# A change to a kernel

A Trainium2 kernel in raw Bass. Each change is traced through the code before it is run; then its result is given, and at the end why.

## The inputs

From the reference program:

~~~python
D_MODEL = 2048
BATCH = 1
SEQ = 256
DEPTH = 1
NSA_HEADS = 16
NSA_GROUPS = 4
NSA_HEADS_PER_GROUP = NSA_HEADS // NSA_GROUPS
NSA_HEAD_DIM = 64
NSA_ROPE_DIM = NSA_HEAD_DIM // 4
CMP_BLOCK = 32
CMP_STRIDE = 16
CMP_HIDDEN = 256
SEL_BLOCK = 64
SEL_TOPK = 16
WINDOW = 512
N_NSA_BRANCHES = 3
MLA_HEADS = 16
MLA_Q_RANK = 512
MLA_KV_RANK = 256
MLA_NOPE_DIM = 64
MLA_ROPE_DIM = 32
MLA_V_DIM = 64
PEER_HEADS = 8
PEER_N_KEYS = 128
PEER_N_EXPERTS = PEER_N_KEYS * PEER_N_KEYS
PEER_QUERY_DIM = 256
PEER_TOPK = 16
PEER_TOKEN_BLOCK = 128
N_BRANCHES = 2
ROPE_THETA = 500000.0
NORM_EPS = 1e-6
Q_BLOCK = 128
SEL_Q_BLOCK = 32
NEG_INF = -1e30
FORCE_BONUS = 1e4
IN_SIZES = (NSA_HEADS * NSA_HEAD_DIM,
            N_NSA_BRANCHES * 2 * NSA_GROUPS * NSA_HEAD_DIM,
            N_NSA_BRANCHES * NSA_HEADS,
            MLA_Q_RANK,
            MLA_KV_RANK,
            MLA_ROPE_DIM,
            N_BRANCHES * D_MODEL)
IN_COLS = sum(IN_SIZES)
~~~

The reference program's inputs, by name, type and shape:

~~~text
x: float32 [1, 256, 2048]
c: float32 [1, 2048]
positions: int32 [1, 256]
ada_w: float32 [1, 2048, 12288]
ada_b: float32 [1, 12288]
attn_pre_g: float32 [1, 2048]
attn_post_g: float32 [1, 2048]
w_in: float32 [1, 2048, 7504]
cmp_pe: float32 [1, 2, 32, 64]
cmp_w1: float32 [1, 2, 2048, 256]
cmp_b1: float32 [1, 2, 256]
cmp_w2: float32 [1, 2, 256, 64]
mla_q_norm_g: float32 [1, 512]
mla_w_q_up: float32 [1, 512, 1536]
mla_kv_norm_g: float32 [1, 256]
mla_w_kv_up: float32 [1, 256, 2048]
w_branch_nsa: float32 [1, 1024, 2048]
w_branch_mla: float32 [1, 1024, 2048]
w_out: float32 [1, 2048, 2048]
ffn_pre_g: float32 [1, 2048]
ffn_post_g: float32 [1, 2048]
peer_w_q: float32 [1, 2048, 2048]
peer_sub_keys: float32 [1, 8, 2, 128, 128]
peer_u: float32 [1, 16384, 2048]
peer_v: float32 [1, 16384, 2048]
~~~

## The kernel

This version passes the check below. Parts that the changes do not touch are left out, as marked.

~~~python
from contextlib import ExitStack
import numpy as np
import concourse.bass as bass
from concourse import mybir
ALU = mybir.AluOpType
ACT = mybir.ActivationFunctionType
AX_X = mybir.AxisListType.X
F32 = mybir.dt.float32
F32R = mybir.dt.float32r
I32 = mybir.dt.int32
U32 = mybir.dt.uint32
P = 128
D = 2048
SEQ = 256
NT = SEQ // P
KD = D // P
NC = 512
HEADS, GROUPS, HD = 16, 4, 64
# ... lines 19 to 21 left out
CB, CS, CH = 32, 16, 256
NCMP = (SEQ - CB) // CS + 1
# ... lines 24 to 40 left out
WSLOTS = 8
# ... lines 42 to 65 left out
def build(nc, x, c, positions, ada_w, ada_b, attn_pre_g, attn_post_g, w_in, cmp_pe, cmp_w1, cmp_b1, cmp_w2,
# ... lines 67 to 76 left out
    w1_v = cmp_w1.rearrange("l s (j p) n -> p (l s) j n", p=P)
    u_tab = peer_u.rearrange("l e d -> (l e) d")
    v_tab = peer_v.rearrange("l e d -> (l e) d")
    with ExitStack() as ctx:
        def sem(name):
            return ctx.enter_context(nc.semaphore(name))
        KW = 256
        AR, WR, PR, GR, ER, FR, ACCR, IR, SR, TR = 16, 32, 27, 32, 32, 32, 8, 8, 6, 4
# ... lines 85 to 90 left out
        o_g = o_p + PR * KW
        o_e = o_g + GR * KW
# ... lines 93 to 97 left out
        def at(off, *dims):
            n = int(np.prod(dims))
            v = arena[:, off:off + n]
            names = ["a", "b", "c", "d", "e"][:len(dims)]
            if len(dims) > 1:
                v = v.rearrange("p (" + " ".join(names) + ") -> p " + " ".join(names), **dict(zip(names, dims)))
            return v
        def split_at(name, off, *dims, dt=F32R):
            return nc.alloc_sbuf_tensor_at(name, [P, *dims], dt, offset=arena_at + 4 * off)
        hT = at(o_a, KD, SEQ)
        wring = at(o_w, WSLOTS, 2, NC)
        w1ring = at(o_w, WSLOTS, 4, CH)
        proj = at(o_p, NT, GM0)
        gates = at(o_g, NT, 2, D)
        x_tok = at(o_g, NT, D)
        X0 = at(o_g + 16 * KW, NT, D)
        ada_ring = at(o_e, ADA_SLOTS, D)
        mod_const = at(o_f, 3, KD)
        mod_cols = at(o_f + KW, 2, KD)
        acc = at(o_c, D)
# ... lines 118 to 122 left out
        k2dup = at(o_f + 8 * KW, 2, NT, GROUPS, 2, HD)
        KT2 = at(o_f + 16 * KW, 2, GROUPS, SEQ)
# ... lines 125 to 131 stand in the diff
        Pc = at(o_g + 18 * KW, NT, HEADS, 32)
        w2k = at(o_g + 22 * KW, 2, 2, HD)
        w2v = at(o_g + 23 * KW, 2, HD)
        lat_junk = at(o_g + 24 * KW, MQ)
        krst = at(o_g + 31 * KW, NT, MD)
# ... lines 137 to 151 left out
        wide = at(o_w, WSLOTS, 2 * NC)
        wide2 = at(o_p, W2SLOTS, 2 * NC)
        merged = [at(o_a, D), at(o_e + 24 * KW, D)]
        mergedT = [at(o_a + 8 * KW, KD, P), at(o_f + 16 * KW, KD, P)]
        y, h2T = merged, mergedT
        X = [at(o_g, D), at(o_g + 16 * KW, D)]
        h2 = [at(o_g + 8 * KW, D), at(o_g + 24 * KW, D)]
        gate_a_row = [at(o_c, D), at(o_f + 24 * KW, D)]
        scale_f_row, shift_f_row = at(o_e, D), at(o_e + 8 * KW, D)
        ys = at(o_f + 8 * KW, D)
# ... lines 162 to 168 left out
        ada_late = at(o_p + 19 * KW, D)
        scores = [at(o_i, PH, 2 * NK), at(o_e + 24 * KW, PH, 2 * NK)]
        gate_f_row = at(o_f + 8 * KW, D)
# ... lines 172 to 179 left out
        Urow0 = [at(o, D) for o in early_u]
        Vrow0 = [at(o, D) for o in early_v]
# ... lines 182 to 184 left out
        Urow = [at(o, D) for o in slots_u]
        slot_sem = [5, 6, 7] + [(first_free + i) % RING0 for i in range(RING0)]
        sem_base = [16 * len(range(i, PH * TOPK, RING0)) if i < RING0 else 0 for i in slot_sem]
        Vrow = [at(o, D) for o in slots_v]
        def sb(name, shape, dt=F32):
            return ctx.enter_context(nc.sbuf_tensor(name, shape, dt))
        ident = sb("ident", [P, P])
        ones = sb("ones", [P, P])
        causal = sb("causal", [P, 2 * P])
        cmask = sb("cmask", [P, NT, NCMP])
        cmask01 = sb("cmask01", [P, NT, NCMP])
# ... lines 196 to 199 left out
        pos_f = sb("pos_f", [P, NT])
        ccol = sb("ccol", [P, KD])
# ... lines 202 to 209 stand in the diff
        smax = sb("smax", [P, 2, 2])
        nmax = sb("nmax", [P, 2, 2])
# ... lines 212 to 214 left out
        ysq = sb("ysq", [P, NT, D // NC])
# ... lines 216 to 236 left out
        PS = ctx.enter_context(nc.psum_tensor("PS", [P, 8, 512], F32))
        dve_done, pool_done = sem("dve_done"), sem("pool_done")
        dve_passed, pool_passed = sem("dve_passed"), sem("pool_passed")
        x_in, small_in, rows_in, consts = sem("x_in"), sem("small_in"), sem("rows_in"), sem("consts")
# ... lines 241 to 243 left out
        mod_ready, mod_stored = sem("mod_ready"), sem("mod_stored")
        w_landed = [sem(f"w_landed{i}") for i in range(WSLOTS)]
        w_used = sem("w_used")
# ... lines 247 to 255 left out
        part_out, cmpcols_ready = sem("part_out"), sem("cmpcols_ready")
        kt2_in, kt2_ready, cmpx_ready = sem("kt2_in"), sem("kt2_ready"), sem("cmpx_ready")
        cmph_ready, cmprep_ready, cmpkv_in, cmpkv_ready = (
            sem("cmph_ready"), sem("cmprep_ready"), sem("cmpkv_in"), sem("cmpkv_ready"))
# ... lines 260 to 291 left out
        out_ready, out_stored = sem("out_ready"), sem("out_stored")
        MAIN = (2, 3, 4, 0, 1, 5)
# ... lines 294 to 300 stand in the diff
            early = s if q == len(STEPS) - 1 else s // 2
            FIRST += [(q, WIDE45, k0 + k) for k in range(s)] + [(q, WIDE23, k0 + k) for k in range(early)]
# ... lines 303 to 308 left out
        TAIL = GM0 - TAIL0
        W_C3, W_C4, W_CMP, W_G0 = 40, 48, 56, 64
# ... lines 311 to 316 left out
        def w2_landed(i):
            return 16 * (len(range(i % W2SLOTS, W_BR + MIX, WSLOTS)) + i // W2SLOTS + 1)
        def gate_tile(c_):
            return W_G0 + 8 * c_ if c_ < 6 else W_G5 + 8 * (c_ - 6)
# ... lines 321 to 354 left out
        def ada_slot(r):
            if r < KD:
                return r % 4, 16 * (KD + r // 4 + 1)
            if r < ADA_NSA:
                return r % 2, 16 * (KD + KD // 4 + (r - KD) // 2 + 1)
            i, (k, s) = 16 * (KD + KD // 4), divmod(r - ADA_NSA, 3)
            return s, i + 16 * (k + 1 + ((ADA_NSA - KD) // 2 if s < 2 else 0))
        def ada_place(r):
            return ada_late if r >= ADA_NSA and ada_slot(r)[0] == 2 else ada_ring[:, ada_slot(r)[0], :]
        block = ctx.enter_context(nc.Block())
        @block.sync
        def _(sp):
            for t in range(NT):
                sp.dma_start(X0[:, t, :], x_v[:, t, :]).then_inc(x_in, 16)
            def load(m, src, cols=NC):
                if m >= WSLOTS:
                    sp.wait_ge(w_used, m - WSLOTS + 1)
                sp.dma_start(wring[:, m % WSLOTS, :, 0:cols], src).then_inc(w_landed[m % WSLOTS], 16)
# ... lines 373 to 375 left out
            for m, (q, kind, k) in enumerate(FIRST):
# ... lines 377 to 379 left out
                else:
                    if m >= WSLOTS:
                        sp.wait_ge(w_used, m - WSLOTS + 1)
                    c0 = (MAIN[0] if kind == WIDE23 else MAIN[2]) * NC
                    sp.dma_start(wide[:, m % WSLOTS, :], win_v[:, k, c0:c0 + 2 * NC]).then_inc(w_landed[m % WSLOTS], 16)
            load_chunk(W_C3, MAIN[3] * NC)
            load_chunk(W_C4, MAIN[4] * NC)
            for k in range(8):
# ... lines 388 to 394 stand in the diff
                for k in range(2):
                    load(W_QUP + 2 * n + k, qup_v[:, 2 * k:2 * k + 2, n * NC:(n + 1) * NC])
            for n in range(CH_KVUP):
                load(W_KVUP + n, kvup_v[:, 0:2, n * NC:(n + 1) * NC])
            for c_ in range(6, CH_GATE):
                load_chunk(gate_tile(c_), GM0 + GATES[c_] * NC)
            def mix_src(i):
                stage, half, k = i // 32, i // 16 % 2, i % 16
                cols = slice(half * 2 * NC, (half + 1) * 2 * NC)
# ... lines 404 to 406 left out
            def mod_row(dst, k, landed):
                sp.dma_start(dst, mod_dram[k, :].partition_broadcast(P)).then_inc(landed, 16)
            for i in range(MIX):
                m = W_BR + i
                sp.wait_ge(w_used, m - WSLOTS + 1)
                if QUERIES <= i < QUERIES + NARROW:
                    n, k = (i - QUERIES) // 8, 2 * ((i - QUERIES) % 8)
                    sp.dma_start(wring[:, m % WSLOTS, :, :], wpq_v[:, k:k + 2, n * NC:(n + 1) * NC]).then_inc(
                        w_landed[m % WSLOTS], 16)
                else:
                    sp.dma_start(wide[:, m % WSLOTS, :], mix_src(i)).then_inc(w_landed[m % WSLOTS], 16)
# ... lines 418 to 434 left out
            for i in range(MIX):
                if i >= W2SLOTS:
                    sp.wait_ge(w2_used, i - W2SLOTS + 1)
                sp.dma_start(wide2[:, i % W2SLOTS, :], mix_src(i)).then_inc(w_landed[i % W2SLOTS], 16)
# ... lines 439 to 447 left out
            sp.wait_ge(out_stored, 16 * (1 + D // NC))
        @block.gpsimd
        def _(pool):
# ... lines 451 to 461 left out
            def ada_row(r):
# ... lines 463 to 470 left out
                pool.dma_start(ada_place(r), ada_v[:, j, seg * D:(seg + 1) * D]).then_inc(
                    ada_in[ada_slot(r)[0]], 16)
            ada_first(0)
            pool.memset(ident[:, :], 0.0).then_inc(pool_done, 1)
# ... lines 475 to 480 left out
            pool.affine_select(out=ident[:, :], in_=ident[:, :], compare_op=ALU.not_equal, fill=1.0, base=0,
# ... lines 482 to 484 left out
            for t in range(NT):
                pool.affine_select(out=cmask[:, t, :], in_=cmask[:, t, :], compare_op=ALU.is_ge, fill=NEG,
                                   base=t * P - CB + 1, pattern=[[-CS, NCMP]], channel_multiplier=1).then_inc(consts, 1)
                pool.affine_select(out=cmask01[:, t, :], in_=cmask01[:, t, :], compare_op=ALU.is_ge, fill=0.0,
                                   base=t * P - CB + 1, pattern=[[-CS, NCMP]], channel_multiplier=1).then_inc(consts, 1)
# ... lines 490 to 493 left out
            def twice(dst, src, ready):
                for copy in range(2):
                    pool.tensor_copy(dst[:, :, copy, :], src.rearrange("p (g d) -> p g d", g=GROUPS)).then_inc(ready, 1)
# ... lines 497 to 512 left out
            pool.wait_ge(cmpx_ready, 2)
            for t in range(NT):
                for b in range(2):
                    v0 = KV0 + ((b + 1) * 2 + 1) * GROUPS * HD
# ... lines 517 to 523 stand in the diff
            pool.wait_ge(kT_dve, 2)
            pool.wait_ge(vkeep_ready, 4)
            pool.wait_ge(cmpkv_ready, 2)
# ... lines 527 to 530 left out
            for odd in range(2):
                half = slice(HD * odd, HD * odd + HD)
# ... lines 533 to 536 left out
            for j in range(4):
                rows32, odd = slice(32 * j, 32 * j + 32), j % 2
# ... lines 539 to 567 left out
            def v_row0(i):
                if i >= RING0:
                    pool.wait_ge(v0_free, i - RING0 + 1)
                else:
                    pool.wait_ge(w_used, W_BR + MIX - 6 + 2 * min(i, 3))
# ... lines 573 to 603 left out
            for k in range(POOL_GATED):
                cols = slice(k * NC, (k + 1) * NC)
# ... lines 606 to 608 left out
        def _(act):
            with nc.allow_non_contiguous_dma("a few hundred words"):
                act.dma_start(ccol[:, :], c.rearrange("o (p j) -> (o p) j", p=P)).then_inc(c_in, 16)
# ... lines 612 to 620 stand in the diff
            def root(n, col, cnt):
                act.wait_ge(msq_ready, n)
                nc.scalar.activation(rstd[:, col:col + cnt], msq[:, col:col + cnt], ACT.Sqrt).then_inc(root_ready, 1)
# ... lines 624 to 626 left out
            for t in range(NT):
                ins = nc.scalar.activation(x_tok[:, t, :], X0[:, t, :], ACT.Square, scale=float(D) ** -0.5,
# ... lines 629 to 631 left out
            nc.scalar.activation(rstd[:, RMS_X:RMS_X + NT], msq[:, RMS_X:RMS_X + NT], ACT.Sqrt, bias=eps[:, 0:1]).then_inc(
# ... lines 633 to 636 left out
            for n, (q, t) in enumerate(TURNS):
                act.wait_ge(tr_done, n + 1)
# ... lines 639 to 646 stand in the diff
                    d = dst(t)
                    ins = nc.scalar.copy(d, PS[:, ((n % 2) * 2 if bank is None else bank) + t, 0:d.shape[-1]])
# ... lines 649 to 652 left out
            def gate_chunk_out(c_):
                act.wait_ge(w_used, gate_tile(c_) + 8)
                for t in range(NT):
                    ins = nc.scalar.copy(gates_v[:, t, GATES[c_] * NC:(GATES[c_] + 1) * NC], PS[:, 6 + t, :])
                ins.then_inc(gate_out, 1)
            def mod_store(k):
                act.wait_ge(mod_ready, k + 1)
                act.dma_start(mod_dram[k, :].rearrange("(k n) -> k n", k=4), mod_sb[k:P:32, :]).then_inc(mod_stored, 16)
            def part_copy(q, kind):
                act.wait_ge(w_used, first_done(q, kind))
                cols = slice(0, NC) if kind == WIDE45 else slice(NC, NC + TAIL)
                for t in range(NT):
                    dst = partial[(q - 1) % PARTS][:, t, cols] if q else proj[:, t, G0 + cols.start:G0 + cols.stop]
                    ins = nc.scalar.copy(dst, PS[:, 6 + t, 0:cols.stop - cols.start])
# ... lines 667 to 674 left out
            act.dma_start(qg_row, mla_q_norm_g[0, :].partition_broadcast(P)).then_inc(rows_in, 16)
            act.dma_start(kvg_row, mla_kv_norm_g[0, :].partition_broadcast(P)).then_inc(rows_in, 16)
            w2_v = cmp_w2.rearrange("l s (h p) d -> p (l s) h d", p=P)
# ... lines 678 to 683 stand in the diff
                              ada_b[0, (2 + k) * D:(3 + k) * D].rearrange("(k n) -> k n", k=4)).then_inc(modrow_in, 16)
            for k, gain in ((0, attn_post_g), (2, ffn_pre_g), (3, ffn_post_g)):
# ... lines 686 to 690 left out
            for b in range(4):
                act.wait_ge(kt2_in, b + 1)
                nc.scalar.copy(KT2[HD:P, b // 2, 2 * (b % 2):2 * (b % 2) + 2, 0:SEQ - 1],
# ... lines 694 to 705 stand in the diff
                nc.scalar.copy(kT[:, j // 2, 2 * (j % 2):2 * (j % 2) + 2, :].rearrange("p g t -> p (g t)"),
                               PS[:, (6, 7, 4, 5)[j], :]).then_inc(kT_act, 1)
                if j == 0:
                    chunk_out(5, gate_tile(0) + 8, lambda t: gates_v[:, t, 0:NC], pj_out, 2)
            for j in (0, 2):
                act.wait_ge(qT_in, j + 1)
                nc.scalar.copy(qT[:, :, 2 * j:2 * j + 2, :].rearrange("p t a c -> p t (a c)"),
# ... lines 713 to 719 left out
            chunk_out(7, gate_tile(1) + 8, lambda t: gates_v[:, t, GATES[1] * NC:(GATES[1] + 1) * NC], pj_out, 0)
            act.wait_ge(lat_in, 1)
            nc.scalar.copy(cqT[:, :, 0:P], PS[:, 6, :].rearrange("p (a b) -> p a b", b=P)).then_inc(lat_act, 1)
            act.wait_ge(lat_in, 3)
            nc.scalar.copy(ckvT.rearrange("p j t -> p (j t)"), PS[:, 2, :]).then_inc(lat_act, 1)
            act.wait_ge(pct_in, 1)
            nc.scalar.copy(PcT[:, :, 0:2, :].rearrange("p t g c -> p t (g c)"),
                           PS[:, 4, :].rearrange("p (t n) -> p t n", t=NT)).then_inc(pct_act, 1)
            def softmax_exp(t, n):
                r, K = n % 2, (t + 1) * P
                act.wait_ge(nmax_ready, t * UNITS + n + 1)
                for hh in range(2):
                    part = s_prob[t][:, r, hh * K:(hh + 1) * K]
                    ins = nc.scalar.activation(part, part, ACT.Exp, bias=nmax[:, r, hh:hh + 1],
# ... lines 734 to 736 left out
            def probs_out(t, n):
# ... lines 738 to 741 left out
                nc.scalar.copy(probT[t][:, n % 2, :], PS[:, 6 if t else 2, 0:2 * (t + 1) * P]).then_inc(pt_out, 1)
            def out_out(t, q):
                act.wait_ge(weighed, t * UNITS + (4 * (q + 1) if q < GROUPS else NSA_UNITS + q - GROUPS + 1))
                if q < GROUPS:
                    for hh in range(2):
                        ins = nc.scalar.copy(oT[t][:, 2 * q + hh, :], PS[:, 5 + 2 * hh if t else 3 + hh, 0:P])
                else:
                    ins = nc.scalar.copy(oT[t][:, PAIRS + q - GROUPS, :], PS[:, 5 if t else 3 + q % 2, 0:P])
# ... lines 750 to 774 left out
            for r in range(2):
                nc.scalar.copy(mT[MN:MD, r, P:3 * P], PS[MN:MD, 5, 0:SEQ]).then_inc(kr_out, 1)
# ... lines 777 to 793 left out
            def used(t, i):
                act.wait_ge(w2_used if t else w_used, i if t else W_BR + i)
            def gates_sigmoid(c_):
                for t in range(NT):
                    for b in range(2):
                        part = gates[:, t, b, c_ * NC:(c_ + 1) * NC]
                        nc.scalar.activation(part, part, ACT.Sigmoid).then_inc(gate_sig, 1)
# ... lines 801 to 804 left out
            def keys_out(b):
                act.wait_ge(sk_tr, b + 1)
                nc.scalar.copy(skT[:, 4 * b:4 * b + 4, :], PS[:, b, :].rearrange("p (a b) -> p a b", b=P)).then_inc(sk_out, 1)
# ... lines 808 to 825 left out
            def queries_out(t, n):
# ... lines 827 to 829 left out
                nc.scalar.copy(qry, PS[:, 4 + n, :]).then_inc(q_nat, 1)
            def queries_turned(t, n):
# ... lines 832 to 834 left out
                nc.scalar.copy(qryT, PS[:, 4 + n // 2 * 2, :].rearrange("p (k t) -> p k t", t=P)).then_inc(q_out, 1)
# ... lines 836 to 839 left out
            def fetch(src):
                nc.scalar.copy(sst.rearrange("p s n -> p (s n)"), src).then_inc(sst_ready, 1)
# ... lines 842 to 922 left out
            def diags(cols):
                for e in cols:
                    nc.scalar.activation(diag[e % 8], ident[:, :], ACT.Copy, scale=coef[:, e:e + 1]).then_inc(diag_ready, 1)
            for s in range(SLOTS):
# ... lines 927 to 944 left out
                if s % BATCH == BATCH - 1 and u < PH:
                    cols = slice(b % 4 * BATCH, b % 4 * BATCH + BATCH)
                    act.wait_ge(u0_free, (b + 1) * BATCH)
                    nc.scalar.activation(act_g[:, cols], dots[:, cols], ACT.Gelu_apprx_tanh).then_inc(gelu_ready, 1)
# ... lines 949 to 960 left out
            def unit(r, first=False, last=False):
# ... lines 962 to 966 left out
                for b in range(TOPK // BATCH):
                    cols = slice(b * BATCH, (b + 1) * BATCH)
                    act.wait_ge(u_free, r * TOPK + (b + 1) * BATCH)
                    nc.scalar.activation(act_g[:, cols], dots[:, cols], ACT.Gelu_apprx_tanh).then_inc(gelu_ready, 1)
# ... lines 971 to 990 left out
        def _(pe):
            def tile_ready(m):
                pe.wait_ge(w_landed[m % WSLOTS], 16 * (m // WSLOTS + 1))
            def products(bank, m, w, k, lhs, ktiles, cols=NC):
                kk = 2 * w + k
                for t in range(NT):
                    ins = nc.tensor.matmul(PS[:, bank + t, 0:cols], lhs[:, kk, t * P:(t + 1) * P],
                                           wring[:, m % WSLOTS, k, 0:cols], start=(kk == 0), stop=(kk == ktiles - 1))
                return ins
            def chunk(bank, m, lhs, ktiles, cols=NC, part=None):
                for w in part or range(ktiles // 2):
                    tile_ready(m + w)
                    for k in range(2):
                        ins = products(bank, m + w, w, k, lhs, ktiles, cols)
                    ins.then_inc(w_used, 1)
            def column_sums(k):
                pe.wait_ge(ada_used, ROW0 + KD * (k + 1))
                if k:
                    pe.wait_ge(mod_ready, k)
                for n in range(4):
                    ins = nc.tensor.matmul(PS[32 * n:32 * n + 32, MOD_BANK[k], :], ones[:, 0:32], acc[:, n * NC:(n + 1) * NC],
# ... lines 1012 to 1015 left out
            for n, (q, t) in enumerate(TURNS):
                pe.wait_ge(xn_ready, t + 1)
                for k in range(4):
                    ins = nc.tensor.transpose(PS[:, n, k * P:(k + 1) * P], x_tok[:, t, (4 * q + k) * P:(4 * q + k + 1) * P],
# ... lines 1020 to 1027 stand in the diff
                pe.wait_ge(ada_used, 2 * (kq + s))
                if q:
                    pe.wait_ge(part_out, 2 * q)
# ... lines 1031 to 1036 left out
            for q, (kq, s) in enumerate(STEPS):
                for m, (_, kind, k0) in enumerate(FIRST):
# ... lines 1039 to 1043 left out
                    tile_ready(m)
# ... lines 1045 to 1048 left out
                    for t in range(NT):
                        for i in range(2):
                            kk, cols = (k0 + i, TAIL) if kind == TAILS else (k0, NC)
                            bank, k1, k2 = ((6, kq, kq + s) if kind == TAILS or kind == WIDE45 and i else
                                            (4 if kind == WIDE45 else 2 * i, 0, KD))
                            ins = nc.tensor.matmul(PS[:, bank + t, 0:cols], hT[:, kk, t * P:(t + 1) * P],
                                                   wring[:, m % WSLOTS, i, 0:cols], start=(kk == k1), stop=(kk == k2 - 1))
                        if t == 1:
                            ins.then_inc(w_used, 1)
# ... lines 1058 to 1060 left out
            chunk(2, W_C3, hT, KD)
            pe.wait_ge(kdup_ready, 8)
            pe.wait_ge(cmpcols_ready, 1)
            pe.wait_ge(pj_out, 3)
            pe.wait_ge(part_out, 2 * len(STEPS))
            for b in range(4):
                for k in range(4):
                    g, t = 2 * (b % 2) + k // 2, k % 2
                    ins = nc.tensor.transpose(PS[:, 4 + b, k * P:(k + 1) * P],
                                              kdup[:, b // 2, t, g, :, :].rearrange("p a d -> p (a d)"), ident[:, :])
                ins.then_inc(kt2_in, 1)
# ... lines 1072 to 1096 stand in the diff
                for h in range(2):
                    ins = nc.tensor.matmul(PS[:, 5, g * HD:(g + 1) * HD],
                                           cmpHrep[:, h, g, :, :].rearrange("p a b -> p (a b)"), w2v[:, h, :],
                                           start=(h == 0), stop=(h == 1))
            ins.then_inc(cmpkv_in, 1)
            pe.wait_ge(kdup_ready, 16)
            for j in range(4):
                if j == 2:
                    chunk(2, gate_tile(0), hT, KD, part=range(4, 8))
                    pe.wait_ge(cmpkv_ready, 2)
                for k in range(4):
                    g, t = 2 * (j % 2) + k // 2, k % 2
                    ins = nc.tensor.transpose(PS[:, (6, 7, 4, 5)[j], k * P:(k + 1) * P],
                                              k2dup[:, j // 2, t, g, :, :].rearrange("p a d -> p (a d)"), ident[:, :])
# ... lines 1111 to 1113 left out
            for j in range(4):
# ... lines 1115 to 1117 left out
                for k in range(4):
                    t, pair = k // 2, 2 * j + k % 2
                    ins = nc.tensor.transpose(PS[:, (6, 7, 4, 5)[j], k * P:(k + 1) * P],
                                              proj[:, t, Q0 + pair * P:Q0 + (pair + 1) * P], ident[:, :])
                ins.then_inc(qT_in, 1)
                if j % 2:
                    chunk(0, gate_tile(1), hT, KD, part=range(j - 1, j + 1))
# ... lines 1125 to 1132 left out
            chunk(0, gate_tile(1), hT, KD, part=range(4, 8))
            pe.wait_ge(lat_ready, 1)
            for t in range(NT):
                for k in range(4):
                    ins = nc.tensor.transpose(PS[:, 6 + t, k * P:(k + 1) * P],
                                              proj[:, t, CQ0 + k * P:CQ0 + (k + 1) * P], ident[:, :])
                ins.then_inc(lat_in, 1)
            pe.wait_ge(pj_out, 6)
            for k in range(2):
                for t in range(NT):
                    ins = nc.tensor.transpose(PS[:, 2, (2 * k + t) * P:(2 * k + t + 1) * P],
                                              proj[:, t, CKV0 + k * P:CKV0 + (k + 1) * P], ident[:, :])
# ... lines 1145 to 1152 left out
            def gate_products(c_, w, k):
# ... lines 1154 to 1157 left out
                if k == 1:
                    ins.then_inc(w_used, 1)
# ... lines 1160 to 1266 left out
            for k in range(CH_QUP + CH_KVUP):
# ... lines 1268 to 1271 left out
                if k < CH_QUP:
                    chunk(2 * (k % 2), W_QUP + 2 * k, cqT, 4)
                else:
                    chunk(2 * (k % 2), W_KVUP + k - CH_QUP, ckvT, 2)
            pe.wait_ge(krst_ready, 1)
            pe.wait_ge(mod_ready, 3)
            for t in range(NT):
                ins = nc.tensor.transpose(PS[0:MD, 5, t * P:(t + 1) * P], krst[:, t, :], ident[:, :])
# ... lines 1280 to 1305 left out
            def turn_merged(t, c_):
                pe.wait_ge(merged_ready, 4 * t + c_ + 1)
                for k in range(4):
                    ins = nc.tensor.transpose(PS[:, 6 + c_ % 2, k * P:(k + 1) * P],
                                              merged[t][:, (4 * c_ + k) * P:(4 * c_ + k + 1) * P], ident[:, :])
# ... lines 1311 to 1316 stand in the diff
            def turn_queries(t, n):
                pe.wait_ge(q_nat, 4 * t + n + 1)
                if n % 2:
                    pe.wait_ge(sc_out, 4 * t + n)
                for k in range(4):
                    ins = nc.tensor.transpose(PS[:, 4 + n // 2 * 2, k * P:(k + 1) * P], qry[:, k * P:(k + 1) * P], ident[:, :])
# ... lines 1323 to 1334 left out
            def row_across(k, n, bank):
                return nc.tensor.matmul(PS[:, bank, :], ident[0:16, 4 * k + n:4 * k + n + 1].to_broadcast([16, P]),
# ... lines 1337 to 1348 left out
            def tile_of(t, i):
                if t == 0:
                    tile_ready(W_BR + i)
                    return wide[:, (W_BR + i) % WSLOTS, :]
                pe.wait_ge(w_landed[i % W2SLOTS], w2_landed(i))
                return wide2[:, i % W2SLOTS, :]
            def mix(t, i):
# ... lines 1356 to 1365 left out
                if t == 0 and QUERIES <= i < QUERIES + NARROW:
# ... lines 1367 to 1372 left out
                    for j in range(2):
                        ins = nc.tensor.matmul(PS[:, 4 + n, :], h2T[0][:, 2 * w + j, :], wring[:, (W_BR + i) % WSLOTS, j, :],
                                               start=(w + j == 0), stop=(2 * w + j == 15))
                    ins.then_inc(w_used, 1)
# ... lines 1377 to 1390 left out
                used = w2_used if t else w_used
# ... lines 1392 to 1408 left out
            def shift_first(g):
                nc.tensor.matmul(PS[:, 4 + g, :].rearrange("p (a b) -> p a b", b=P), shift_k[0:4, g, :],
                                 ident[0:4, 0:4].unsqueeze(2).to_broadcast([4, 4, P]), start=True, stop=False)
# ... lines 1412 to 1417 left out
            def turn_h2(g):
                for k in range(4):
                    ins = nc.tensor.transpose(PS[:, 4 + g, k * P:(k + 1) * P],
                                              h2[1][:, (4 * g + k) * P:(4 * g + k + 1) * P], ident[:, :])
# ... lines 1422 to 1428 stand in the diff
            pe.wait_ge(shift_in, 32)
            for g in range(4):
# ... lines 1431 to 1504 left out
        def _(dve):
# ... lines 1506 to 1522 left out
            def modulate(q):
                if q == 0:
                    dve.wait_ge(cmpcols_ready, 1)
                    dve.wait_ge(tr_out, len(TURNS))
                k0, s = STEPS[q]
                cols, c0 = slice(k0, k0 + s), 2 * k0
                dve.wait_ge(ada_cols, q + 1)
                ch.did(v.tensor_tensor(mod_cols[:, 0, cols], PS[:, 6, c0:c0 + s], mod_const[:, 0, cols], ALU.add))
                link(v.tensor_tensor(mod_cols[:, 1, cols], PS[:, 6, c0 + s:c0 + 2 * s], mod_const[:, 1, cols], ALU.add))
                link(v.scalar_tensor_tensor(out=mod_cols[:, 1, cols], in0=mod_cols[:, 1, cols], scalar=1.0,
                                            in1=mod_const[:, 2, cols], op0=ALU.add, op1=ALU.mult))
                for k in range(k0, k0 + s):
                    v.tensor_scalar(hT[:, k, :], hT[:, k, :], mod_cols[:, 1, k:k + 1], mod_cols[:, 0, k:k + 1],
# ... lines 1536 to 1539 left out
            for n, (q, j0, rows_) in enumerate(ADA_FIRST):
                part, wid = first_acc(q), 2 * STEPS[q][1] * P
# ... lines 1542 to 1545 left out
                for k in range(rows_):
                    j, w = j0 + k, ada_ring[:, n % ADA_SLOTS, k * wid:(k + 1) * wid]
                    if j:
# ... lines 1549 to 1552 left out
                        ins = v.scalar_tensor_tensor(out=part, in0=w, scalar=csil[:, j:j + 1], in1=part,
                                                     op0=ALU.mult, op1=ALU.add)
                    else:
                        ins = v.tensor_scalar(part, w, csil[:, j:j + 1], None, ALU.mult)
# ... lines 1557 to 1564 left out
            def reduced(r, k):
# ... lines 1566 to 1568 left out
                for part in PI_PARTS:
                    link(v.scalar_tensor_tensor(out=ang[:, r, :], in0=ang[:, 2, :], scalar=-part, in1=ang[:, r, :],
                                                op0=ALU.mult, op1=ALU.add))
            for k in range(16):
# ... lines 1573 to 1579 stand in the diff
            link(ins)
            reduced(0, 0)
            link(v.tensor_scalar(ang[:, 1, :], ang[:, 0, :], float(np.pi / 2), None, ALU.add))
# ... lines 1583 to 1607 left out
            def rope(c0, heads, done):
                for t in range(NT):
                    src = proj[:, t, c0:c0 + heads * HD].rearrange("p (h d) -> p h d", d=HD)
                    sin = sincos[:, 0, t, 0:16:2].unsqueeze(1).to_broadcast([P, heads, H8])
                    cos = sincos[:, 1, t, 0:16:2].unsqueeze(1).to_broadcast([P, heads, H8])
                    ins = rotate(src[:, :, 0:H8], src[:, :, H8:NROPE], [ropeT[:, k, t, 0:heads, :] for k in range(4)], sin, cos)
                    link(ins) if t == 0 else ins.then_inc(done, 1)
            def mod_out(k):
# ... lines 1616 to 1619 left out
                link(v.tensor_tensor(mod_sb, PS[:, MOD_BANK[k], :], mod_bias, ALU.add))
                v.scalar_tensor_tensor(out=mod_sb, in0=mod_sb, scalar=1.0 if k == 2 else 0.0, in1=mod_gain,
                                       op0=ALU.add, op1=ALU.mult).then_inc(mod_ready, 1)
# ... lines 1623 to 1646 left out
            dve.wait_ge(cmpcols_ready, 1)
            for s in range(2):
                for hi in range(2):
                    raw = KT2[:, s, :, :].rearrange("p g (b l) -> p l g b", l=CS)[:, 0:CS:2, :, hi:hi + NCMP]
                    pe_c = cmp_cols[:, s * 16 + hi * 8:s * 16 + hi * 8 + 8]
                    pe_c = pe_c.unsqueeze(2).unsqueeze(3).to_broadcast([P, 8, GROUPS, NCMP])
                    ins = v.tensor_tensor(cmpX[:, s, hi * 8:hi * 8 + 8, :].rearrange("p l (g b) -> p l g b", g=GROUPS),
                                          raw, pe_c, ALU.add)
                ins.then_inc(cmpx_ready, 1)
# ... lines 1656 to 1658 left out
                ada_row(r)
            mod_out(0)
# ... lines 1661 to 1683 stand in the diff
                dve.wait_ge(kT_in, j + 1)
                v.tensor_copy(kT[:, j // 2, 2 * (j % 2):2 * (j % 2) + 2, :].rearrange("p g t -> p (g t)"),
                              PS[:, (6, 7, 4, 5)[j], :]).then_inc(kT_dve, 1)
            for r in range(KD + 6, ADA_NSA):
                ada_row(r)
            for j in (1, 3):
# ... lines 1690 to 1696 stand in the diff
            v.memset(krst, 0.0)
            link(rotate(kr[:, :, 0:H16], kr[:, :, H16:MROPE], tmp, sincos[:, 0, :, :], sincos[:, 1, :, :]))
# ... lines 1699 to 1705 left out
            cm = cmask[:, :, :].unsqueeze(2).to_broadcast([P, NT, HEADS, NCMP])
            cps = PS[:, 4, :].rearrange("p (t h b) -> p t h b", t=NT, h=HEADS)[:, :, :, 0:NCMP]
            link(v.tensor_tensor(csc4, cps, cm, ALU.add))
            link(v.tensor_reduce(cstat[:, 0, :], csc, AX_X, ALU.max))
            v.tensor_tensor(csc, csc, cstat[:, 0, :].unsqueeze(2).to_broadcast([P, NT * HEADS, NCMP]),
# ... lines 1711 to 1725 left out
            link(v.tensor_tensor(csc, csc, cstat[:, 3, :].unsqueeze(2).to_broadcast([P, NT * HEADS, NCMP]), ALU.mult))
            cm01 = cmask01[:, :, :].unsqueeze(2).to_broadcast([P, NT, HEADS, NCMP])
            v.tensor_tensor(Pc[:, :, :, 0:NCMP], csc4, cm01, ALU.mult).then_inc(cprob_ready, 1)
# ... lines 1729 to 1747 left out
            def normalise(t, n):
# ... lines 1749 to 1755 left out
                for hh in range(2):
                    part = s_prob[t][:, r, hh * K:(hh + 1) * K]
# ... lines 1758 to 1784 left out
            def used(t, i):
                dve.wait_ge(w2_used if t else w_used, i if t else W_BR + i)
# ... lines 1787 to 1850 left out
            v.tensor_scalar(diag_r, ident[:, :], stat[:, 7:8], None, ALU.mult).then_inc(diag_made, 1)
# ... lines 1852 to 1914 left out
            def finish(t):
                dve.wait_ge(row_out, 4)
                if t:
# ... lines 1918 to 1921 left out
                    dve.wait_ge(y_sum, D // NC)
# ... lines 1923 to 2055 left out
~~~

## The check

Each version is built for the chip and then run in the instruction-level simulator with its race detector on. The run must end, and the outputs must be finite and agree with the reference within bounds. A version can fail by a data race, a semaphore race, a deadlock, NaN or inf, wrong values, a read of memory that it has not written, or a refusal by the build. The simulator fills memory that was never written with NaN and refuses most reads of bytes that still belong to an earlier tile. The race detector takes semaphore waits and drains, with what follows from them, as order. Queue order serves between TensorE's matmuls and transposes, except in the row-tile case below; on another engine it does not order a compute instruction's write after an earlier compute instruction's read, whatever the distance. It also counts as data races, when nothing orders them, two engines on one PSUM bank and 32-partition quadrant, reads included; two matmuls from different row tiles of one tiling mode into one bank and quadrant; and two Pool instructions in which different Q7 cores both read or both write the same 16 partitions, the cores being counted from each operand's start partition. A wait on an engine's compute instruction covers its earlier compute instructions. Most reads of SBUF or PSUM bytes last written under another tensor's name are refused, padding included.

## Change 1, to the kernel above

~~~diff
--- before.py
+++ after.py
@@ -125,7 +125,9 @@
         cmpX = at(o_f + 24 * KW, 2, CB // 2, GROUPS * NCMP)
         ropeT = at(o_g + 2 * KW, 4, NT, HEADS, 8)
         cmpHrep = at(o_g + 6 * KW, 2, GROUPS, 4, 32)
-        cmpH = at(o_g + 10 * KW, 2, 2, GROUPS * NCMP)
+        cmpH = at(o_g + 10 * KW, 2, GROUPS * NCMP)
+        cmpB = at(o_g + 26 * KW, CH)
+        cmpN = at(o_g + 27 * KW, CH)
         qg_row = at(o_g + 11 * KW, MQ)
         kvg_row = at(o_g + 13 * KW, MKV)
         csc = at(o_g + 14 * KW, NT * HEADS, NCMP)
@@ -202,8 +204,8 @@
         csil = sb("csil", [P, KD])
         msq = sb("msq", [P, 16])
         rstd = sb("rstd", [P, 16])
-        cmp_rows = sb("cmp_rows", [36 + 3 * KD, P])
-        cmp_cols = sb("cmp_cols", [P, 36])
+        cmp_rows = sb("cmp_rows", [32 + 3 * KD, P])
+        cmp_cols = sb("cmp_cols", [P, 32])
         gnsa = sb("gnsa", [P, NT, 3 * HEADS])
         cstat = sb("cstat", [P, 4, NT * HEADS])
         sums, stat = cstat[:, 0, 0:12].rearrange("p (a b) -> p a b", a=3), cstat[:, 1, 0:8]
@@ -294,7 +296,7 @@
         QTRS = D // NC
         STEPS = tuple((k, 2) for k in range(0, KD, 2))
         PARTS = 4
-        MOD_BANK, ADA_NSA = (3, 5, 5, 5), 2 * KD - 8
+        MOD_BANK, ADA_NSA = (3, 5, 5, 0), 2 * KD - 8
         WIDE45, WIDE23, TAILS = range(3)
         FIRST = []
         for q, (k0, s) in enumerate(STEPS):
@@ -388,7 +390,7 @@
                 m = W_CMP + k
                 sp.wait_ge(w_used, m - WSLOTS + 1)
                 sp.dma_start(w1ring[:, m % WSLOTS, :, :],
-                             w1_v[:, k // 4, 4 * (k % 4):4 * (k % 4) + 4, :]).then_inc(w_landed[m % WSLOTS], 16)
+                             w1_v[:, k % 2, 4 * (k // 2):4 * (k // 2) + 4, :]).then_inc(w_landed[m % WSLOTS], 16)
             for c_ in range(6):
                 load_chunk(gate_tile(c_), GM0 + GATES[c_] * NC)
             for n in range(CH_QUP):
@@ -517,7 +519,7 @@
                     pool.tensor_copy(v_keep[:, t, b, :], proj[:, t, v0:v0 + GROUPS * HD]).then_inc(vkeep_ready, 1)
             for r in range(KD, KD + 8):
                 ada_row(r)
-            pool.wait_ge(cmph_ready, 2)
+            pool.wait_ge(cmph_ready, 3)
             ch.did(pool.memset(vz, 0.0))
             ch.did(pool.memset(vcz, 0.0))
             pool.wait_ge(kT_act, 2)
@@ -612,9 +614,8 @@
             with nc.allow_non_contiguous_dma("a few hundred words"):
                 act.dma_start(pos_i[:, :], positions.rearrange("o (t p) -> p (o t)", p=P)).then_inc(small_in, 16)
             act.dma_start(cmp_rows[0:32, :], cmp_pe.rearrange("l s (i e) d -> (l s i) (e d)", e=2)).then_inc(small_in, 16)
-            act.dma_start(cmp_rows[32:36, :], cmp_b1.rearrange("l s (h n) -> (l s h) n", n=P)).then_inc(small_in, 16)
-            act.dma_start(cmp_rows[36:36 + 2 * KD, :], ada_b[0, 0:2 * D].rearrange("(k n) -> k n", n=P)).then_inc(small_in, 16)
-            act.dma_start(cmp_rows[36 + 2 * KD:36 + 3 * KD, :],
+            act.dma_start(cmp_rows[32:32 + 2 * KD, :], ada_b[0, 0:2 * D].rearrange("(k n) -> k n", n=P)).then_inc(small_in, 16)
+            act.dma_start(cmp_rows[32 + 2 * KD:32 + 3 * KD, :],
                           attn_pre_g.rearrange("l (k n) -> (l k) n", n=P)).then_inc(small_in, 16)
             act.wait_ge(c_in, 16)
             nc.scalar.activation(csil[:, :], ccol[:, :], ACT.Silu).then_inc(silu_ready, 1)
@@ -639,8 +640,8 @@
                 nc.scalar.copy(hT[:, 4 * q:4 * q + 4, t * P:(t + 1) * P],
                                PS[:, n, :].rearrange("p (a b) -> p a b", b=P)).then_inc(tr_out, 1)
             act.wait_ge(tr_done, len(TURNS) + 1)
-            nc.scalar.copy(mod_const.rearrange("p a b -> p (a b)"), PS[:, 7, 36:36 + 3 * KD])
-            nc.scalar.copy(cmp_cols[:, :], PS[:, 7, 0:36]).then_inc(cmpcols_ready, 1)
+            nc.scalar.copy(mod_const.rearrange("p a b -> p (a b)"), PS[:, 7, 32:32 + 3 * KD])
+            nc.scalar.copy(cmp_cols[:, :], PS[:, 7, 0:32]).then_inc(cmpcols_ready, 1)
             def chunk_out(n, used, dst, out_sem, bank=None):
                 act.wait_ge(w_used, used)
                 for t in range(NT):
@@ -678,6 +679,8 @@
             for copy in range(2):
                 act.dma_start(w2k[:, :, copy, :], w2_v[:, 0, :, :]).then_inc(rows_in, 16)
             act.dma_start(w2v, w2_v[:, 1, :, :]).then_inc(rows_in, 16)
+            for s in range(2):
+                act.dma_start(cmpB[64 * s:64 * s + 64, :], cmp_b1[0, s, :].partition_broadcast(64)).then_inc(rows_in, 16)
             act.wait_ge(rows_set, 2)
             for k in range(4):
                 act.dma_start(mod_bias[k:P:32, :],
@@ -694,12 +697,12 @@
                                PS[HD:P, 4 + b, :].rearrange("p (g t) -> p g t", g=2)[:, :, 1:SEQ]).then_inc(kt2_ready, 1)
             main_out(4, W_C4 + 8)
             for s in range(2):
-                act.wait_ge(w_used, W_CMP + 4 * (s + 1))
-                for h in range(2):
-                    ins = nc.scalar.activation(cmpH[:, s, h, :], PS[:, 4 + 2 * s + h, 0:GROUPS * NCMP], ACT.Gelu_apprx_tanh,
-                                               bias=cmp_cols[:, 32 + 2 * s + h:33 + 2 * s + h])
-                ins.then_inc(cmph_ready, 1)
+                act.wait_ge(cmpx_ready, 2 + s + 1)
+                part = cmpN[64 * s:64 * s + GROUPS * NCMP, :]
+                nc.scalar.activation(part, part, ACT.Gelu_apprx_tanh).then_inc(cmph_ready, 1)
             mod_store(0)
+            act.wait_ge(cmpkv_in, 1)
+            nc.scalar.copy(cmpH, PS[:, 6, 0:2 * P].rearrange("p (h n) -> p h n", h=2)[:, :, 0:GROUPS * NCMP]).then_inc(cmph_ready, 1)
             act.wait_ge(ada_used, ROW0 + KD)
             for j in (0, 2):
                 act.wait_ge(kT_in, j + 1)
@@ -1020,8 +1023,8 @@
                                               ident[:, :])
                 ins.then_inc(tr_done, 1)
             pe.wait_ge(tr_out, len(TURNS))
-            pe.wait_ge(small_in, 16 * 5)
-            rows_n = 36 + 3 * KD
+            pe.wait_ge(small_in, 16 * 4)
+            rows_n = 32 + 3 * KD
             nc.tensor.transpose(PS[:, 7, 0:rows_n], cmp_rows[:, :], ident[0:rows_n, 0:rows_n]).then_inc(tr_done, 1)
             def modulation_sums(q):
                 kq, s = STEPS[q]
@@ -1072,25 +1075,33 @@
             chunk(0, W_C4, hT, KD)
             pe.wait_ge(pj_out, 4)
             column_sums(0)
-            for k in range(8):
-                s = k // 4
-                if k % 4 == 0:
-                    pe.wait_ge(cmpx_ready, s + 1)
-                tile_ready(W_CMP + k)
+            pe.wait_ge(cmpx_ready, 2)
+            for j4 in range(4):
+                for s in range(2):
+                    tile_ready(W_CMP + 2 * j4 + s)
                 for kk in range(4):
-                    j = 4 * (k % 4) + kk
-                    for h in range(2):
-                        ins = nc.tensor.matmul(PS[:, 4 + 2 * s + h, 0:GROUPS * NCMP],
-                                               w1ring[:, (W_CMP + k) % WSLOTS, kk, h * P:(h + 1) * P],
-                                               cmpX[:, s, j, :], start=(j == 0), stop=(j == CB // 2 - 1))
-                ins.then_inc(w_used, 1)
+                    j = 4 * j4 + kk
+                    for s in range(2):
+                        ins = nc.tensor.matmul(PS[64 * s:64 * s + GROUPS * NCMP, 4, 0:CH], cmpX[:, s, j, :],
+                                               w1ring[:, (W_CMP + 2 * j4 + s) % WSLOTS, kk, :],
+                                               start=(j == 0), stop=(j == CB // 2 - 1))
+                        if kk == 3:
+                            ins.then_inc(w_used, 1)
             pe.wait_ge(mod_ready, 1)
-            chunk(2, gate_tile(0), hT, KD, part=range(4))
-            pe.wait_ge(rows_in, 16 * 5)
+            chunk(2, gate_tile(0), hT, KD, part=range(2))
             pe.wait_ge(cmph_ready, 2)
             for h in range(2):
+                for s in range(2):
+                    rows60 = slice(64 * s, 64 * s + GROUPS * NCMP)
+                    ins = nc.tensor.transpose(PS[:, 6 + s, h * P:h * P + GROUPS * NCMP],
+                                              cmpN[rows60, h * P:(h + 1) * P], ident[rows60, rows60])
+            ins.then_inc(cmpkv_in, 1)
+            chunk(2, gate_tile(0), hT, KD, part=range(2, 4))
+            pe.wait_ge(rows_in, 16 * 7)
+            pe.wait_ge(cmph_ready, 3)
+            for h in range(2):
                 ins = nc.tensor.matmul(PS[:, 4, 0:GROUPS * NCMP], w2k[:, h, :, :].rearrange("p a d -> p (a d)"),
-                                       cmpH[:, 0, h, :], start=(h == 0), stop=(h == 1))
+                                       cmpH[:, h, :], start=(h == 0), stop=(h == 1))
             ins.then_inc(cmpkv_in, 1)
             pe.wait_ge(cmprep_ready, 2)
             for g in range(GROUPS):
@@ -1311,6 +1322,8 @@
                 ins.then_inc(mtr_in, 1)
             def turn_keys(b):
                 pe.wait_ge(sk_in, 16)
+                if b == 0:
+                    pe.wait_ge(mod_ready, 4)
                 for k in range(4):
                     ins = nc.tensor.transpose(PS[:, b, k * P:(k + 1) * P], sk_raw[:, 4 * b + k, :], ident[:, :])
                 ins.then_inc(sk_tr, 1)
@@ -1422,7 +1435,6 @@
                 ins.then_inc(h2tr_in, 1)
             pe.wait_ge(o_out, OUTS)
             pe.wait_ge(gate_out, 6)
-            pe.wait_ge(mod_ready, 4)
             for i in range(64):
                 mix(0, i)
             pe.wait_ge(sk_out, 4)
@@ -1573,7 +1585,7 @@
                 f = float(np.float32(500000.0) ** np.float32(-k * (2.0 / MROPE)))
                 ins = v.memset(freq[:, k:k + 1], f)
             link(ins)
-            dve.wait_ge(small_in, 16 * 5)
+            dve.wait_ge(small_in, 16 * 4)
             link(v.tensor_copy(pos_f[:, :], pos_i[:, :]))
             for t in range(NT):
                 ins = v.tensor_scalar(ang[:, 0, t * 16:(t + 1) * 16], freq[:, :], pos_f[:, t:t + 1], None, ALU.mult)
@@ -1661,23 +1673,28 @@
             dve.wait_ge(pj_out, 5)
             dve.wait_ge(rope_ready, 3)
             rope(Q0, HEADS, q_roped)
+            dve.wait_ge(rows_in, 16 * 7)
+            for s in range(2):
+                rows60 = slice(64 * s, 64 * s + GROUPS * NCMP)
+                dve.wait_ge(w_used, W_CMP + 7 + s)
+                v.tensor_tensor(cmpN[rows60, :], PS[rows60, 4, 0:CH], cmpB[rows60, :], ALU.add).then_inc(cmpx_ready, 1)
             for r in range(KD, KD + 4):
                 ada_row(r)
-            dve.wait_ge(cmph_ready, 2)
+            dve.wait_ge(cmpkv_in, 1)
             for h in range(2):
-                src = cmpH[:, 1, h, :].rearrange("p (g b) -> p g b", g=GROUPS)
+                src = PS[:, 7, h * P:h * P + GROUPS * NCMP].rearrange("p (g b) -> p g b", g=GROUPS)
                 for copy in range(4):
                     ins = v.tensor_copy(cmpHrep[:, h, :, copy, 0:NCMP], src)
                 ins.then_inc(cmprep_ready, 1)
             for r in range(KD + 4, KD + 6):
                 ada_row(r)
             link(v.memset(kcz, 0.0))
-            dve.wait_ge(cmpkv_in, 1)
+            dve.wait_ge(cmpkv_in, 2)
             for odd in range(2):
                 half = slice(HD * odd, HD * odd + HD)
                 ins = v.tensor_copy(kcz[half, :, odd, 0:NCMP], PS[half, 4, 0:GROUPS * NCMP].rearrange("p (g b) -> p g b", g=GROUPS))
             ins.then_inc(cmpkv_ready, 1)
-            dve.wait_ge(cmpkv_in, 2)
+            dve.wait_ge(cmpkv_in, 3)
             v.tensor_copy(vc.rearrange("p g d -> p (g d)"), PS[:, 5, 0:GROUPS * HD]).then_inc(cmpkv_ready, 1)
             dve.wait_ge(ada_used, ROW0 + KD)
             for j in (1, 3):
@@ -1690,7 +1707,7 @@
                 dve.wait_ge(qT_in, j + 1)
                 v.tensor_copy(qT[:, :, 2 * j:2 * j + 2, :].rearrange("p t a c -> p t (a c)"),
                               PS[:, (6, 7, 4, 5)[j], :].rearrange("p (t n) -> p t n", t=NT)).then_inc(qT_dve, 1)
-            dve.wait_ge(rows_in, 16 * 5)
+            dve.wait_ge(rows_in, 16 * 7)
             dve.wait_ge(q_roped, 1)
             kr = proj[:, :, KR0:KR0 + MROPE]
             tmp = [ropeT[:, k, :, 0:2, :].rearrange("p t a b -> p t (a b)") for k in range(4)]
~~~

### Trace

1. The hunks in order.
   - Views: `cmpH` shrinks to 2x60 words at o_g+10KW. `cmpB` (256 words) is new at o_g+26KW and `cmpN` (256 words) at o_g+27KW.
   - `cmp_rows` becomes 80 rows, and `cmp_cols` 32 columns.
   - `MOD_BANK[3]` goes from bank 5 to bank 0.
   - The `w1_v` load order becomes s = k % 2, block k // 2.
   - Pool waits `cmph_ready` 3.
   - ACT small DMAs go from five to four, and the column offsets from 36 to 32.
   - Two `cmpB` DMAs are added on `rows_in`.
   - ACT Gelu runs in place on `cmpN`; a bank 6 copy to `cmpH` is added.
   - PE: `small_in` 64, 80-row transpose, compression products with tokens on partitions in bank 4, four transposes into banks 6 and 7, `rows_in` 112.
   - `mod_ready` 4 moves from before `mix` into `turn_keys(0)`.
   - DVE: `small_in` 64, bias adds, `cmpHrep` read from bank 7, `cmpkv_in` thresholds +1, `rows_in` 112.

2. Do the small inputs add up? The DMAs are `pos_i`, `cmp_rows[0:32]`, `[32:64]` and `[64:80]`, so 4x16 = 64, as both waits say. Rows: 32+48 = 80, and `ada_b[0, 0:4096]` gives 32 rows of 128. The transpose writes PS[:,7,0:80]. `mod_const` reads 32:80, which is 48 = 3*16 columns. `cmp_cols` is indexed by s*16+hi*8+0..7, at most 31. The old columns 32..35 served only the removed Gelu bias among printed lines.

3. Space for the new views. `lat_junk` covers 24KW..26KW (MQ columns, 512 by the rank constant). `krst` starts at 31KW, `w2v` ends before 24KW. So 26KW and 27KW are free of those. They do lie in X0[:,1] (24..32KW). Is X0 dead when the `cmpB` DMA lands? ACT has waited `tr_done` for every turn; PE transposed x_tok only after `xn_ready` t+1, so X0 has been normalised by then. `w2k` at 22KW lies in X0 too and is loaded just before. The gates view also covers 26..28KW: t=1 with GATES value 5. The first two gate copies, at value 0 and GATES[1], come after PE has moved beyond `cmph_ready` 3, hence after the last read of `cmpN` and `cmpB`. Where `partial` lies is left out.

4. `rows_in`: `qg_row`, `kvg_row`, `w2k` twice, `w2v`, `cmpB` twice make 7, so 112. Both printed waits say 16*7, and the new DVE wait too. All are full totals, so no partial count is relied upon. `cmpB` rows 0..63 get s=0 and 64..127 get s=1; each DMA is [64, 256] and matches `cmp_b1[0, s, :]` (CH = 256). No ACT wait on DVE work of this phase stands in front of these DMAs in the printed lines.

5. Weight tiles. Load k=0: s 0, j 0..3; k=1: s 1, j 0..3; k=5: s 1, j 8..11; k=7: s 1, j 12..15. PE reads tile W_CMP+2*j4+s; for j4=2, s=1 that is k=5. They agree. Release: at kk==3, s=0 takes `w_used` to 57, s=1 to 58; the last pair gives 63 and 64. Each increment follows all four products of its tile, so slot reuse by tile m+8 is safe.

6. Are the new products legal and sound? Stationary `cmpX[:, s, j, :]` is [128, 60], moving is [128, 256], output is partitions 64s..64s+59 of bank 4, columns 0..255. The output starts at 0 or 64, both legal column tiles. The two groups are open at once in one bank. Does one start clear the other's bits? The Trainium skill's PSUM page makes the zero region bank x written quadrants: 0 and 1 for s=0, 2 and 3 for s=1. They stay independent. Both use all 128 rows, so there is no row-tile clash.

7. DVE reads while PE writes? For s=0 the wait is `W_CMP + 7` = 63, reached after the final s=0 product. The final s=1 product may still run in bank 4, but in quadrants 2 and 3, while DVE reads partitions 0..59. For s=1 the wait is 64. The add has one PSUM input and one SBUF input starting on the same partition, and all 60 rows read were written.

8. ACT: `cmpx_ready` counts 1 and 2 from cmpX, then 3 and 4 from the adds, all on DVE. ACT waits 3 and 4, matching s=0 and s=1. Pool's and PE's waits for 2 keep their meaning. Gelu(x + b) is the former function with the bias added beforehand.

9. Transposes. `cmpN[rows60, ...]` is [60, 128] and `ident[rows60, rows60]` is an identity block on the same partitions; the output is [128, 60] at h*128. These are row tiles at 0 and 64. Do they share a bank? s=0 writes bank 6 only and s=1 bank 7 only, so no pair of row tiles meets. Earlier readers of 6 and 7: `part_out` was waited for in full, and the KT2 copies precede cmpX, covered by `cmpx_ready` 2 as far as the left-out kt2_ready wait shows. `cmpkv_in` 1 sits on the final transpose, and a wait on it covers the earlier ones.

10. Readers. ACT reads bank 6 columns 0..59 and 128..187 to `cmpH` (branch 0). DVE reads bank 7 to `cmpHrep` (branch 1). Before the k2dup transposes overwrite banks 6 and 7, PE has waited `cmph_ready` 3 and `cmprep_ready` 2. Before the w2k product writes bank 4 on all partitions, `cmph_ready` 2 implies both DVE adds. `cmpkv_in` then counts 2 for w2k and 3 for w2v; DVE waits 2, then 3.

11. Is there a cycle? PE needs `cmph_ready` 2, so ACT needs `cmpx_ready` 4, so DVE needs `pj_out` 5 (ACT's `main_out(4)`, issued earlier), `rows_in`, and `w_used` 64 (PE, earlier). ACT's `mod_store(0)` needs `mod_ready` 1, which DVE gives before its rope. PE's gate tiles 64..67 need slots freed by 57..60. DVE then runs rows KD..KD+3 and waits `cmpkv_in` 1, which PE reaches without Pool's later work. Pool's row KD+7 shares a slot with KD+5, which DVE uses after `cmprep_ready`, not depending on Pool's vz memsets. All closes. Gate parts are range(2), (2,4), (4,8): eight tiles once each.

12. Pool's `cmph_ready` 3 follows `cmpkv_in` 1, hence the end of all cmpX and cmpN reads, so memsets over either would be ordered.

13. `MOD_BANK[3] = 0`. `column_sums(3)` writes bank 0 in four column tiles and `mod_out(3)` reads it. Who uses bank 0 next? `turn_keys(0)` writes PS[:, 0, :] and now waits `mod_ready` 4. `mix(0, 0..63)` loses the wait; the wait for `sk_out` 4 stands after those 64, which fits those products staying off banks 0..3. The call sites of `column_sums(3)` and `turn_keys`, the banks of `mix` and the score banks are left out, so neither a conflict nor a cycle can be shown. The old wait before `mix` at least placed `column_sums(3)` before it.

14. Weighing: no fault follows from the printed lines. The riskiest new access is the bank 4 pair of accumulations with DVE reading one half early; disjoint quadrants and `W_CMP + 7 + s` close it. The residual risk is bank 0 with its moved wait. The forecast is a pass.

Verdict before the run: it passes the check (chance of passing: 77 in 100).

### Result

The version passed the check.

## Why change 1 passed

A near version failed with a data race:

~~~text
PsumBankConflict: PSUM bank conflict (core 0): PE WRITE(PS) and the earlier PE WRITE(PS) both use PSUM bank 6, partitions 0-31, and nothing orders them: the earlier instruction is PE instruction #350 and engine PE is only synchronized with PE instructions through #341. PSUM collision: two Tensor Engine matmuls from different row tiles (stationary operands at SBUF partitions 0 and 64, tiling mode 64x128) write the same PSUM bank quadrant (partitions 0-127 and 0-127) without ordering. The PE array runs different row tiles of one tiling mode concurrently; on trn2 this is NRT error 1004 (PSUM_COLLISION) at 4 or more fp32 columns per matmul and silently wrong sums at 1-2 columns.
[cut]
~~~

From that version to this one:

~~~diff
--- before.py
+++ after.py
@@ -1094,5 +1094,5 @@
                 for s in range(2):
                     rows60 = slice(64 * s, 64 * s + GROUPS * NCMP)
-                    ins = nc.tensor.transpose(PS[:, 6, h * P + 64 * s:h * P + 64 * s + GROUPS * NCMP],
+                    ins = nc.tensor.transpose(PS[:, 6 + s, h * P:h * P + GROUPS * NCMP],
                                               cmpN[rows60, h * P:(h + 1) * P], ident[rows60, rows60])
             ins.then_inc(cmpkv_in, 1)
@@ -1683,5 +1683,5 @@
             dve.wait_ge(cmpkv_in, 1)
             for h in range(2):
-                src = PS[:, 6, h * P + 64:h * P + 64 + GROUPS * NCMP].rearrange("p (g b) -> p g b", g=GROUPS)
+                src = PS[:, 7, h * P:h * P + GROUPS * NCMP].rearrange("p (g b) -> p g b", g=GROUPS)
                 for copy in range(4):
                     ins = v.tensor_copy(cmpHrep[:, h, :, copy, 0:NCMP], src)
~~~

The new step turns `cmpN`, which holds one branch on partitions 0 to 59 and the other on 64 to 123. `cmpN[rows60, ...]` therefore gives transposes with stationary operands at partitions 0 and 64, two row tiles of one mode, and nothing waits between them. Each writes all 128 partitions.

`PS[:, 6 + s, h * P:h * P + GROUPS * NCMP]` keeps branch 0 in bank 6 and branch 1 in bank 7, so the two row tiles never meet in a bank. The near version wrote `PS[:, 6, h * P + 64 * s:...]`. Its columns were disjoint, yet its message names bank 6 and row tiles 0 and 64 in mode 64x128. The rule is in that message, in the check and in the Trainium skill's PSUM page: queue order does not serve across row tiles of one tiling mode that write one bank and quadrant, and disjoint columns do not help.

The same line also parts the readers. After `cmpkv_in` 1, ACT copies bank 6 into `cmpH` while DVE copies bank 7 into `cmpHrep`. In the near version both would have read bank 6 with nothing between them, likely a second conflict (the printed part of the message does not show it).

In bank 4 all the products use the full 128 rows, and the branches lie in different quadrants.

On a chip. No chip run of this version is shown, and a pass in the simulator leaves that open.

The trace in hindsight. The forecast was right. Step 9 decided it: "s=0 writes bank 6 only and s=1 bank 7 only". The near version's message confirms that rule. Recounted: `w_used` runs 57 to 64 and the s=0 add waits for 63; `rows_in` ends at 112; `cmpx_ready` 3 and 4 match the adds; `cmpkv_in` runs 1, 2, 3. Step 14 ranked bank 4 as riskiest, though the place shown to break was that of step 9. Steps 3, 9 and 13 rested partly on left-out lines: where `partial` lies, the `kt2_ready` wait, and the call sites and banks around `column_sums(3)`. The pass settles these for the checker, including bank 0 with its moved `mod_ready` 4 wait.

To carry over. When a change splits TensorE operands between start partitions 0 and 64, check that the two row tiles of one tiling mode do not write one PSUM bank and quadrant unless a wait or an explicit drain separates them, and that ACT and DVE do not read one bank and quadrant unordered; disjoint columns are not enough.
